# A change to a kernel

A Trainium2 kernel in raw Bass. Each change is traced through the code before it is run; then its result is given, and at the end why.

## The inputs

From the reference program:

~~~python
D_MODEL = 1024
BATCH = 1
SEQ = 512
DEPTH = 1
CHUNK = 64
SUB_CHUNK = 16
HG_DK = 128
HG_HEADS = D_MODEL // HG_DK
HG_DV = D_MODEL // HG_HEADS
HG_FD = HG_HEADS * HG_DK
HG_DI = HG_HEADS * HG_DV
LB_TAIL_LOGIT = 2.0
GM_BLOCK = 128
GM_WIDTH = D_MODEL
GM_GROUPS = 8
GM_CG = GM_WIDTH // GM_GROUPS
D_FF = -(-8 * D_MODEL // (3 * 256)) * 256
IN_WIDTH = 2 * HG_FD + 2 * HG_DI + 2 * GM_WIDTH + 2 * D_MODEL
IN_SPLITS = (HG_FD, 2 * HG_FD, 2 * HG_FD + HG_DI, 2 * HG_FD + 2 * HG_DI,
             2 * HG_FD + 2 * HG_DI + GM_WIDTH, 2 * HG_FD + 2 * HG_DI + 2 * GM_WIDTH,
             2 * HG_FD + 2 * HG_DI + 2 * GM_WIDTH + D_MODEL)
DEEPNORM_ALPHA = (2.0 * DEPTH) ** 0.25
DEEPNORM_BETA = (8.0 * DEPTH) ** -0.25
LN_EPS = 1e-5
RMS_EPS = 1e-6
_first_inputs = first_inputs
_narrow_inputs = first_inputs
DEPTH_2 = 2
HEAD_DIM = 64
ATTN_Q_HEADS = 8
ATTN_KV_HEADS = 2
ATTN_GROUP = ATTN_Q_HEADS // ATTN_KV_HEADS
ATTN_WIDTH = ATTN_Q_HEADS * HEAD_DIM
WINDOW = 128
def setup_inputs(seed=0):
    out = dict(first_inputs(seed))
    for name, value in second_inputs(seed + 1).items():
        if name != "x":
            out[name + "_2"] = value
    return out
def setup_inputs(seed=0):
    import zlib
    import numpy as np
    out = dict(_drawn_inputs(seed))
    spreads = {}
    factors = {'norm1_g_2': 5.833,
     'attn_q_norm_g_2': 200.0,
     'attn_k_norm_g_2': 200.0,
     'attn_sinks_2': 64.0,
     'rwkv_w2_2': 64.0,
     'rwkv_a0_2': 8.0,
     'rwkv_k_k_2': 200.0,
     'rwkv_k_a_2': 8.0,
     'rwkv_lnx_g_2': 200.0,
     'rwkv_lnx_b_2': 200.0,
     'norm2_g_2': 29.341}
    for name, (base, spread) in spreads.items():
        noise = np.random.default_rng([zlib.crc32(name.encode()), seed]).standard_normal(out[name].shape)
        drawn = base * np.exp(spread * noise) if base else spread * noise
        out[name] = jnp.asarray(drawn.astype(out[name].dtype))
    for name, factor in factors.items():
        out[name] = (out[name] * factor).astype(out[name].dtype)
    return out
~~~

## The kernel

This version passes the check below. Parts that the changes do not touch are left out, as marked.

~~~python
from contextlib import ExitStack
import numpy as np
import concourse.bass as bass
from concourse import mybir
F32, F32R = mybir.dt.float32, mybir.dt.float32r
ALU, ACT, AX = mybir.AluOpType, mybir.ActivationFunctionType, mybir.AxisListType
P = 128
T = 512
D = 1024
DT = D // P
FF = 2816
FT = FF // P
# ... lines 13 to 17 left out
BLK = 128
NBLK = T // BLK
PAIRS = 4
ALPHA = 2.0 ** 0.25
RWKV_DECAY = float(np.exp(np.float32(-0.5)))
KB = 256
# ... lines 24 to 30 left out
    at, out = 0, {}
# ... lines 32 to 35 left out
CONST, N_CONST = columns([("ident", 128), ("ones", 128), ("blk1", 128), ("chunk_start", T), ("upper", 64), ("incl", 64),
                          ("lower0", 64), ("level", 6 * 64), ("band", 256),
                          ("dup", 256), ("cd", 4), ("eps", 4)])
TABLE, N_TABLE = columns([("cos", T), ("sin", T), ("dmat", 8 * 128), ("xi", 4 * 128), ("zeta", 4 * 128), ("rot", 128)])
PAR1, N_PAR1 = columns([("c", 8), ("b_ada", 48), ("lb0", 8), ("lb1", 8), ("hg_w", 1), ("gm_w", 8), ("gm_b", 8),
                        ("b_gate", 16), ("ln1_w", 8), ("ln1_b", 8), ("ln2_w", 8), ("ln2_b", 8)])
PAR2, N_PAR2 = columns([("norm1", 8), ("norm2", 8), ("qg", 1), ("kg", 1), ("sinks", 8), ("mu", 14), ("w0", 4), ("a0", 4),
                        ("k_k", 4), ("k_a", 4), ("r_k", 4), ("ln_g", 4), ("ln_b", 4)])
MASKED = -1.0e30
HG = {"ks": 76, "state": 84, "val_t": 88, "kdec_t": 90, "k": 32, "lf": 34, "cum": 36, "qs": 38, "e1": 40, "qi": 42,
      "kdec": 104.5, "st": 106.5, "val": 34, "o": 38, "sq": 32, "rstd": 36}
RP = {"rn": 0, "kk": 8, "kb": 10, "cs": 40, "cx": 42, "ei": 84, "ex": 86, "e": 92, "rk": 94}
# ... lines 48 to 54 stand in the diff
    with ctx:
        def sb(name, cols, dt=F32):
            return ctx.enter_context(nc.sbuf_tensor(name, [P, cols], dt))
        sems = {}
        def sem(name):
            if name not in sems:
                sems[name] = ctx.enter_context(nc.semaphore(name))
            return sems[name]
        FILL = 8 * 128
        w_raw = sb("w_raw", 2 * FILL)
# ... lines 65 to 70 stand in the diff
        par1 = sb("par1", N_PAR1)
        par2 = sb("par2", LAYERS * N_PAR2)
        mod = sb("mod", 48)
        cond = sb("cond", 8)
        lbs = sb("lbs", 16)
        lbt = sb("lbt", 32)
        small = sb("small", 64)
        arena = sb("arena", int(ARENA_KB * KB))
# ... lines 79 to 84 stand in the diff
            if isinstance(at, int):
                return arena[:, lo + at:lo + at + n]
            return arena[:, bass.ds(lo + at, n)]
        def tile(t, n, at):
            return t[:, at:at + n] if isinstance(at, int) else t[:, bass.ds(at, n)]
        def C(name, n, at=0):
            return tile(con, n, CONST[name] + at)
        def TB(name, n, at=0):
            return A(92, n, TABLE[name] + at)
        def P1(name, at=0, n=1):
            return tile(par1, n, PAR1[name] + at)
        def P2(l, name, at=0, n=1):
            return tile(par2, n, l * N_PAR2 + PAR2[name] + at)
        def bank(b, n=512, at=0):
# ... lines 99 to 105 stand in the diff
            return ap.unsqueeze(1).broadcast_to([ap.shape[0], n, ap.shape[1]])
        def each(ap, n):
            return ap.unsqueeze(2).broadcast_to([ap.shape[0], ap.shape[1], n])
        w_loaded = [sem(f"w_loaded{s}") for s in range(2)]
# ... lines 110 to 121 left out
        def _(sp):
# ... lines 123 to 126 left out
            for k in range(2):
                sp.dma_start(A(16 * k, 16 * KB), dram["w_ada"][k]).then_inc(sem(f"ada_in{k}"), 16)
            for f in range(2):
                sp.dma_start(w_raw[:, f * FILL:(f + 1) * FILL], dram["fills"][f]).then_inc(w_loaded[f], 16)
            with sp.Fori(0, 5) as i:
                for k in range(2):
                    sp.wait_ge(sem("ada_used"), 2 * i + k + 1)
                    sp.dma_start(A(16 * k, 16 * KB),
                                 dram["w_ada"][bass.ds(2 * i + k + 2, 1)].rearrange("a p n -> (a p) n")).then_inc(sem(f"ada_in{k}"), 16)
            with sp.Fori(0, FILLS // 2 - 1) as i:
                for s in range(2):
                    sp.wait_ge(lo_ready, 2 * i + s + 1)
                    sp.dma_start(w_raw[:, s * FILL:(s + 1) * FILL],
                                 dram["fills"][bass.ds(2 * i + s + 2, 1)].rearrange("a p n -> (a p) n")).then_inc(w_loaded[s], 16)
# ... lines 141 to 145 left out
        def _(pool):
# ... lines 147 to 158 left out
            with pool.Fori(0, LAYERS) as l:
                f0 = l * FILLS_L + FILLS_1
                lo_parts(f0 + 3, 16)
                pool.wait_ge(sem("rp_done"), l * PAIRS + PAIRS)
# ... lines 163 to 176 left out
        def _(pe):
            mm = nc.tensor.matmul
# ... lines 179 to 235 left out
            def transposes(b, src, n=4):
                for k in range(n):
                    ins = nc.tensor.transpose(bank(b, 128, 128 * k), src(k), C("ident", 128))
                return ins
# ... lines 240 to 252 left out
            with pe.Fori(0, HEADS) as h:
# ... lines 254 to 276 left out
                mm(bank(6), C("ones", 128), hg("sq", T), start=True, stop=True).then_inc(sem("hg_var"), 1)
# ... lines 278 to 306 left out
            with pe.Fori(0, LAYERS) as l:
# ... lines 308 to 316 left out
                for n in range(4):
                    mm(bank(n), A(88, 128, 128 * n)[0:64], A(16, T, 12 * T)[0:64], start=True, stop=True).then_inc(sem("rw_lora"), 1)
                pe.wait_ge(sem("rp_mx"), l + 1)
                for n in range(4):
                    mm(bank(4 + n), A(88, 128, 128 * n)[64:128], A(16, T, 12 * T)[64:128], start=True, stop=True).then_inc(sem("rw_lora"), 1)
                for n in range(4):
                    pe.wait_ge(sem("rw_lev"), 12 * l + n + 1)
                    mm(bank(n), A(88, 128, 512 + 128 * n), A(16, T, 13 * T), start=True, stop=True).then_inc(sem("rw_lora"), 1)
                with pe.Fori(0, PAIRS) as p:
                    pe.wait_ge(sem("rp_rk"), 4 * l + p + 1)
                    mm(bank(5), C("blk1", 128), rp("rk", T), start=True, stop=True).then_inc(sem("rp_bn"), 1)
                with pe.Fori(0, NCH) as c:
# ... lines 329 to 373 left out
                    product(5, ("a", "state"), ("ak", "v_t")).then_inc(sem("rc_w"), 1)
# ... lines 375 to 380 left out
                    for p in pairs:
                        y = bank(7, 64, 64 * p)
                        mm(y, bd("state", p), r(p), start=True, stop=False)
                        mm(y, bd("us", p), rc("rbk", 64, 128 * p), start=False, stop=False)
                        ins = mm(y, bd("v_t", p), rc("rbk", 64, 128 * p + 64), start=False, stop=True)
                    ins.then_inc(sem("rc_y"), 1)
                    product(4, ("b_t", "us"), ("k_t", "v_t")).then_inc(sem("rc_n"), 1)
                pe.wait_ge(sem("rc_st"), (l + 1) * (NCH + 1))
                for h in range(2):
                    for p in (2 * h, 2 * h + 1):
                        ins = mm(bank(4 + p), C("blk1", 128), A(84, T, p * T), start=True, stop=True)
                    ins.then_inc(sem("ro_m"), 1)
                all_out(c0 + 12)
                for h in range(2):
                    pe.wait_ge(sem("ro_s"), 2 * l + h + 1)
                    for p in (2 * h, 2 * h + 1):
                        ins = mm(bank(p), C("blk1", 128), A(100, T, p * T), start=True, stop=True)
# ... lines 398 to 402 left out
                mm(bank(4), C("blk1", 128), at("sq", T), start=True, stop=True).then_inc(sem("ak_ss"), 1)
                transposes(5, lambda k: A(14, 128, 128 * k)).then_inc(sem("av_tr"), 1)
                pe.wait_ge(sem("ak_n"), l + 1)
                for j in range(2):
                    ins = mm(bank(6 + j), C("dup", 128, 128 * j), at("kn", T), start=True, stop=True)
# ... lines 408 to 463 stand in the diff
                gemm(f0 + 72, c0 + 21, 8, ready=sem("mix_lo"), value=8 * l + 16)
                mean_of_squares(2 * l + 1, "rms", lambda t: A(16, T, t * T))
                gemm(f0 + 80, c0 + 23, 44, ready=sem("rms_x"), value=8 * l + 8)
                gemm2816(f0 + 124, c0 + 34, l * FT + 2 * FT)
        @block.scalar
        def _(act):
            fn = nc.scalar.activation
            def hi(f, j):
# ... lines 472 to 474 left out
                fn(w_hi[:, s * FILL:(s + 1) * FILL], w_raw[:, (s % 2) * FILL:(s % 2 + 1) * FILL], ACT.Copy).then_inc(hi_ready, 1)
            def gemm(f, c, n, take=None):
                with act.Fori(0, n // 4) as i:
# ... lines 478 to 485 left out
            def gemm2816(f):
                with act.Fori(0, 2) as i:
# ... lines 488 to 491 left out
            def rstd(name, b, scale, eps, out_ap, done):
                fn(out_ap, bank(b), ACT.Ln, scale=scale, bias=C("eps", 1, eps))
                nc.scalar.drain()
                fn(out_ap, out_ap, ACT.Exp, scale=-0.5).then_inc(sem(done), 1)
            def norm_tail(n, name, eps):
                act.wait_ge(sem(name + "_var"), n + 1)
                rstd(name, 5, 1.0 / D, eps, A(34), name + "_rstd")
            def norm_hi(n, name):
                for q in range(4):
                    act.wait_ge(sem(name + "_u"), 4 * n + q + 1)
                    fn(XH[:, 2 * q * T:(2 * q + 2) * T], A(0, 2 * T, 2 * q * T), ACT.Copy).then_inc(sem(name + "_hi"), 1)
            def layer_norm(n, xc, sq):
                ln_exp_tables()
                for q in range(4):
                    act.wait_ge(sem("ln_xc"), 4 * n + q + 1)
                    fn(sq(2 * q), xc(2 * q), ACT.Square).then_inc(sem("ln_sq"), 1)
                norm_tail(n, "ln", 0)
            def ffn(f, c, n0):
                act.preload_act_table(ACT.Silu)
                with act.Fori(0, FT // 2) as i:
                    for j in range(4):
# ... lines 513 to 515 left out
                        else:
                            act.wait_ge(chunk_out[j], quarter(c) + i + 1)
                            fn(HH[:, bass.ds((2 * i + j // 2) * T, T)], A(105, T, j // 2 * T), ACT.Copy).then_inc(sem("ffn_hi"), 1)
# ... lines 519 to 522 left out
            def first_hi(f):
                act.wait_ge(w_loaded[f % 2], 16 * (f // 2) + 16)
                fn(w_hi[:, f * FILL:(f + 1) * FILL], w_raw[:, (f % 2) * FILL:(f % 2 + 1) * FILL], ACT.Copy).then_inc(hi_ready, 1)
# ... lines 526 to 541 left out
            with act.Fori(0, HEADS) as h:
# ... lines 543 to 556 left out
                fn(hg("val_t", T), bank(5), ACT.Copy).then_inc(sem("hg_tm"), 1)
                act.wait_ge(sem("hg_o"), h + 1)
                fn(hg("sq", T), bank(5), ACT.Square).then_inc(sem("hg_sq"), 1)
# ... lines 560 to 562 left out
                fn(HH[:, bass.ds(h * T, T)], hg("o", T), ACT.Copy).then_inc(sem("hg_hi"), 1)
            act.wait_ge(sem("hg_y"), HEADS)
            act.dma_start(A(32, 8 * 128), dram["gm_ws"]).then_inc(sem("gm_in"), 16)
            act.dma_start(A(36, 8 * 128), dram["gm_bs"].broadcast_to([P, 8 * 128])).then_inc(sem("gm_in"), 16)
# ... lines 567 to 570 left out
            for q in range(4):
                act.wait_ge(sem("ln_xc"), 4 + q + 1)
                fn(A(76, 2 * T, 2 * q * T), A(60, 2 * T, 2 * q * T), ACT.Square).then_inc(sem("ln_sq"), 1)
            act.wait_ge(sem("ln_var"), 2)
            rstd("ln", 5, 1.0 / D, 0, A(105), "ln_rstd")
            with act.Fori(0, 8) as g:
                act.wait_ge(sem("gm_tr"), g + 1)
                fn(A(42), bank(4), ACT.Copy).then_inc(sem("gm_vt"), 1)
# ... lines 579 to 583 left out
            for q in range(4):
                fn(HH[:, 2 * q * T:(2 * q + 2) * T], A(16, 2 * T, 2 * q * T), ACT.Copy).then_inc(sem("gm_hi"), 1)
            def sum_hi(n0):
                def take(i, j):
                    act.wait_ge(sem("mix_sum"), n0 + 4 * i + j + 1)
                    fn(XH[:, bass.ds((4 * i + j) * T, T)], A(60, T, (4 * i + j) * T), ACT.Copy).then_inc(sem("mix_hi"), 1)
# ... lines 590 to 603 left out
            with act.Fori(0, LAYERS) as l:
                f0, c0 = l * FILLS_L + FILLS_1, l * (CHUNKS_L // 4) + CHUNKS_1 // 4
                def rms_norm(k, c):
                    ln_exp_tables()
                    all_out(c)
                    for q in range(4):
                        fn(A(16, 2 * T, 2 * q * T), H[:, 2 * q * T:(2 * q + 2) * T], ACT.Square).then_inc(sem("rms_sq"), 1)
                    norm_tail(2 * l + k, "rms", 1)
                    norm_hi(2 * l + k, "rms")
                def take_at(kb):
                    return lambda i, j, done: fn(A(kb, T, (4 * i + j) * T), bank(j), ACT.Copy).then_inc(done, 1)
                rms_norm(0, c0)
                act.dma_start(A(88, 1024), dram["lora"][bass.ds(l, 1)].rearrange("a p n -> (a p) n")).then_inc(sem("lora_in"), 16)
# ... lines 617 to 625 left out
                fn(rp("rn", 4 * T), rp("rn", 4 * T), ACT.Sqrt).then_inc(sem("rp_rn"), 1)
# ... lines 627 to 636 left out
                with act.Fori(0, PAIRS) as p:
# ... lines 638 to 641 left out
                    fn(rp("ex", T), rp("cx", T), ACT.Exp, scale=-RWKV_DECAY).then_inc(sem("rp_e"), 1)
                act.preload_act_table(ACT.Sigmoid)
                with act.Fori(0, NCH) as c:
                    n = l * NCH + c + 1
                    def take(j):
                        act.wait_ge(fill_done, f0 + 16 + 4 * c + j + 1)
                        fn(rc("spill", T, T * j), bank(j), ACT.Copy if j == 3 else ACT.Sigmoid).then_inc(chunk_out[j], 1)
                        hi(f0 + 16 + 4 * c, j)
                        act.wait_ge(chunk_out[j], c0 + 4 + c + 1)
                        act.dma_start(scratch[bass.ds(l * 32 + 8 * j + c, 1)].rearrange("a p n -> (a p) n"),
                                      rc("spill", T, T * j)).then_inc(spilled[j], 16)
# ... lines 653 to 655 left out
                    fn(rc("v_t", T), bank(7), ACT.Copy).then_inc(sem("rc_trc"), 1)
                    for v in range(1, 6):
                        act.wait_ge(sem("rc_p"), 5 * n - 5 + v)
                        fn(rc("p", T), bank(5), ACT.Copy).then_inc(sem("rc_pc"), 1)
# ... lines 660 to 663 left out
                    fn(rc("p", T), bank(5), ACT.Copy).then_inc(sem("rc_wc"), 1)
                    act.wait_ge(sem("rc_u"), n)
                    fn(rc("us", T), bank(6), ACT.Copy).then_inc(sem("rc_uc"), 1)
                    take(3)
                    act.wait_ge(sem("rc_y"), n)
                    fn(A(84, 4 * T).rearrange("p (a t) -> p a t", a=PAIRS)[:, :, bass.ds(c * CHUNK, CHUNK)],
                       chunks(bank(7, 256)), ACT.Copy).then_inc(sem("rc_yc"), 1)
                    for j in range(4):
                        act.wait_ge(spilled[j], 16 * n)
                def from_scratch(dst, tile, tiles, done):
                    act.dma_start(dst.rearrange("p (a n) -> p a n", n=T),
                                  scratch[bass.ds(l * 32 + tile, tiles)].rearrange("a p n -> p a n")).then_inc(sem(done), 16)
# ... lines 676 to 679 left out
                for h in range(2):
                    act.wait_ge(sem("ro_c"), 2 * l + h + 1)
                    fn(two_pairs(100, h), two_pairs(92, h), ACT.Square).then_inc(sem("ro_s"), 1)
                for h in range(2):
                    act.wait_ge(sem("ro_v"), 2 * l + h + 1)
                    fn(two_pairs(24, h), bank(2 * h, 2 * T), ACT.Ln, scale=1.0 / 64, bias=C("eps", 1, 2))
                    nc.scalar.drain()
                    fn(two_pairs(24, h), two_pairs(24, h), ACT.Exp, scale=-0.5).then_inc(sem("ro_r"), 1)
                for h in range(2):
                    act.wait_ge(sem("ro_y"), 2 * l + h + 1)
                    fn(HH[:, 2 * h * T:(2 * h + 2) * T], two_pairs(92, h), ACT.Copy).then_inc(sem("ro_h"), 1)
                act.wait_ge(sem("ro_l"), 2 * l + 2)
                act.dma_start(A(92, N_TABLE), dram["table"]).then_inc(sem("table_in"), 16)
# ... lines 693 to 695 left out
                from_scratch(A(60, 4 * T), 28, 4, "rq_in")
# ... lines 697 to 701 left out
                fn(at("sq", T), A(12), ACT.Square).then_inc(sem("ak_sq"), 1)
                act.wait_ge(sem("ak_ss"), l + 1)
                rstd("ak", 4, 1.0 / 64, 1, at("rs", T), "ak_rs")
                act.wait_ge(sem("av_tr"), l + 1)
                fn(at("vt", T), bank(5), ACT.Copy)
                act.wait_ge(sem("ak_dup"), l + 1)
# ... lines 708 to 736 stand in the diff
                from_scratch(A(68, 8 * T), 0, 8, "gate_a_in")
                from_scratch(A(84, 8 * T), 16, 8, "gate_c_in")
                gemm512(f0 + 64)
                gemm512(f0 + 68)
                for j in range(8):
                    act.wait_ge(sem("mix_sum"), 16 * l + 16 + j + 1)
                    fn(XH[:, j * T:(j + 1) * T], A(16, T, j * T), ACT.Copy).then_inc(sem("mix_hi"), 1)
# ... lines 744 to 748 left out
        def _(dve):
            tt, ts, stt, cp = nc.vector.tensor_tensor, nc.vector.tensor_scalar, nc.vector.scalar_tensor_tensor, nc.vector.tensor_copy
            def drain():
                nc.vector.drain()
            def lo(dst, src, hi_part):
# ... lines 754 to 757 left out
            def norm_lo(n, name):
                for q in range(4):
                    dve.wait_ge(sem(name + "_hi"), 4 * n + q + 1)
                    s = slice(2 * q * T, (2 * q + 2) * T)
                    lo(XL[:, s], A(0, 2 * T, 2 * q * T), XH[:, s]).then_inc(sem(name + "_x"), 1)
            def layer_norm(n, src, xc, rs, scale, bias, dst, done):
                dve.wait_ge(sem("ln_sum"), n + 1)
                for q in range(4):
                    stt(chunks(xc(2 * q, 2), T), bc(bank(4), 2), -1.0 / D, chunks(src(2 * q, 2), T), ALU.mult, ALU.add).then_inc(sem("ln_xc"), 1)
                dve.wait_ge(sem("ln_rstd"), n + 1)
                for q in range(4):
                    tt(chunks(xc(2 * q, 2), T), chunks(xc(2 * q, 2), T), bc(rs, 2), ALU.mult)
                drain()
                for t in range(DT):
                    ins = ts(dst(t, 1), xc(t, 1), scale(t), bias(t), ALU.mult, ALU.add)
                    if t % 2:
                        ins.then_inc(sem(done), 1)
            def ffn(f, c, n0):
                with dve.Fori(0, FT // 2) as i:
                    for j in (1, 3):
# ... lines 778 to 783 left out
                        lo(HL[:, at_], A(105, T, k * T), HH[:, at_]).then_inc(sem("ffn_lo"), 1)
            def residual(f, c, n, step, scale=None):
                with dve.Fori(0, 2) as i:
                    for j in range(4):
                        dve.wait_ge(fill_done, f + step * (4 * i + j + 1))
                        h = H[:, bass.ds((4 * i + j) * T, T)]
                        if scale:
                            stt(h, bank(j), scale(4 * i + j), h, ALU.mult, ALU.add).then_inc(chunk_out[j], 1)
                        else:
                            tt(h, bank(j), h, ALU.add).then_inc(chunk_out[j], 1)
# ... lines 794 to 824 left out
            with dve.Fori(0, HEADS) as h:
# ... lines 826 to 828 left out
                ts(hg("k", T), hg("lf", T), -1.0, 1.0, ALU.mult, ALU.add).then_inc(sem("hg_f"), 1)
# ... lines 830 to 837 left out
                tt(chunks(hg("kdec", T)), each(last, CHUNK), chunks(hg("cum", T)), ALU.subtract).then_inc(sem("hg_ex"), 1)
# ... lines 839 to 849 left out
                cp(hg("val", T), A(60, T, h * T)).then_inc(sem("hg_q"), 1)
# ... lines 851 to 868 left out
                stt(hg("o", T), hg("o", T), P1("hg_w"), A(16, T, h * T), ALU.mult, ALU.mult).then_inc(sem("hg_out"), 1)
                dve.wait_ge(sem("hg_hi"), h + 1)
                lo(HL[:, bass.ds(h * T, T)], hg("o", T), HH[:, bass.ds(h * T, T)]).then_inc(sem("hg_y"), 1)
            dve.wait_ge(sem("gm_in"), 32)
            nc.vector.memset(chunks(A(32, 1024), 128)[64:128, :, 0:64], 0.0).then_inc(sem("gm_mask"), 1)
            all_out(48)
            layer_norm(1, at_kb(60), at_kb(60), A(105), lambda t: P1("gm_w", t), lambda t: P1("gm_b", t), at_kb(60), "ln_h")
            with dve.Fori(0, 8) as g:
                drain()
                cp(A(40), A(60, T, g * T)).then_inc(sem("gm_vs"), 1)
# ... lines 879 to 888 left out
            for q in range(4):
                dve.wait_ge(sem("gm_hi"), q + 1)
                s = slice(2 * q * T, (2 * q + 2) * T)
                lo(HL[:, s], A(16, 2 * T, 2 * q * T), HH[:, s]).then_inc(sem("gm_lo"), 1)
            all_out(72)
            with dve.Fori(0, 2) as i:
                for j in range(4):
# ... lines 896 to 899 left out
                    tt(A(60, T, k), A(60, T, k), A(76, T, k), ALU.add).then_inc(sem("mix_sum"), 1)
                for j in range(4):
                    k = (4 * i + j) * T
                    dve.wait_ge(sem("mix_hi"), 4 * i + j + 1)
                    lo(XL[:, bass.ds(k, T)], A(60, T, k), XH[:, bass.ds(k, T)]).then_inc(sem("mix_lo"), 1)
# ... lines 905 to 914 left out
            with dve.Fori(0, LAYERS) as l:
# ... lines 916 to 925 left out
                def shift(t, j, done):
# ... lines 927 to 931 left out
                    stt(z, d, P2(l, "mu", t), z, ALU.mult, ALU.add).then_inc(sem("rw_mix"), 1)
# ... lines 933 to 939 left out
                ts(rp("rn", 4 * T), bank(4, 4 * T), 1e-24, None, ALU.max).then_inc(sem("rp_mx"), 1)
                dve.wait_ge(sem("rp_rn"), l + 1)
                nc.vector.reciprocal(rp("rn", 4 * T), rp("rn", 4 * T))
                with dve.Fori(0, PAIRS) as p:
# ... lines 944 to 950 left out
                    tt(rp("cx", T), rp("cs", T), SG, ALU.subtract).then_inc(sem("rp_cs"), 1)
# ... lines 952 to 958 left out
                    stt(rp("rk", T), R, P2(l, "r_k", p), AA, ALU.mult, ALU.mult).then_inc(sem("rp_rk"), 1)
# ... lines 960 to 969 left out
                nc.vector.memset(rc("state", 512), 0.0).then_inc(sem("rc_st"), 1)
                with dve.Fori(0, NCH) as c:
# ... lines 972 to 981 left out
                    level(rc("rbk", 512), 7, C("incl", 64)).then_inc(sem("rc_out"), 1)
# ... lines 983 to 986 left out
                    for v in range(1, 6):
                        if v < 5:
                            level(rc(f"al{(v + 1) % 2}", 512), 4, C("level", 64, 64 * (v + 1)))
                            dve.wait_ge(sem("rc_d"), 4 * n - 4 + v)
                            tt(rc("t", 512), rc("t", 512), bank(6), ALU.add).then_inc(sem("rc_al"), 1)
                        dve.wait_ge(sem("rc_e"), 5 * n - 5 + v)
                        tt(rc("u", 512), rc("u", 512), bank(7), ALU.add).then_inc(sem("rc_uu"), 1)
                    dve.wait_ge(sem("rc_n"), n)
                    tt(rc("state", 512), rc("state", 512), bank(4), ALU.add)
                    drain()
                    dve.wait_ge(sem("rc_yc"), n)
                    el = chunks(rc("el", 32), 8)[:, :, bass.ds(c, 1)].broadcast_to([P, PAIRS, 128])
                    tt(chunks(rc("state", 512), 128), chunks(rc("state", 512), 128), el, ALU.mult).then_inc(sem("rc_st"), 1)
                two_pairs = lambda kb, h: A(kb, 2 * T, 2 * h * T)
                for h in range(2):
                    dve.wait_ge(sem("ro_m"), 2 * l + h + 1)
                    stt(two_pairs(92, h), bank(4 + 2 * h, 2 * T), -1.0 / 64, two_pairs(84, h), ALU.mult, ALU.add).then_inc(sem("ro_c"), 1)
                for h in range(2):
# ... lines 1005 to 1008 left out
                    for p in (2 * h, 2 * h + 1):
                        ts(A(92, T, p * T), A(92, T, p * T), P2(l, "ln_g", p), P2(l, "ln_b", p), ALU.mult, ALU.add)
                    drain()
                    tt(y, y, two_pairs(16, h), ALU.add)
                    drain()
                    tt(y, y, two_pairs(52, h), ALU.mult).then_inc(sem("ro_y"), 1)
                for h in range(2):
                    dve.wait_ge(sem("ro_h"), 2 * l + h + 1)
                    s = slice(2 * h * T, (2 * h + 2) * T)
                    lo(HL[:, s], two_pairs(92, h), HH[:, s]).then_inc(sem("ro_l"), 1)
                def gated(f, c, gate, first, h0):
                    for j in range(8):
# ... lines 1021 to 1027 left out
                        else:
                            tt(g, bank(j % 4), g, ALU.mult).then_inc(chunk_out[j % 4], 1)
                            drain()
                            tt(m, m, g, ALU.add).then_inc(sem("mix_sum"), 1)
                dve.wait_ge(sem("ro_h"), 2 * l + 2)
                dve.wait_ge(sem("gate_b_in"), 16 * l + 16)
                gated(f0 + 48, c0 + 12, 60, True, 0)
                all_out(c0 + 17)
# ... lines 1036 to 1059 stand in the diff
                            nc.vector.reciprocal(small[:, 36:40], small[:, 32:36])
# ... lines 1061 to 1103 stand in the diff
                dve.wait_ge(sem("at_yh"), 2 * l + 2)
                lo(HL[:, 4 * T:8 * T], A(60, 4 * T), HH[:, 4 * T:8 * T]).then_inc(sem("at_y"), 1)
                dve.wait_ge(sem("gate_a_in"), 16 * l + 16)
                gated(f0 + 64, c0 + 17, 68, False, 4)
                dve.wait_ge(sem("gate_c_in"), 16 * l + 16)
                gated(f0 + 68, c0 + 19, 84, False, 8)
                for j in range(8):
                    dve.wait_ge(sem("mix_hi"), 8 * l + 8 + j + 1)
                    lo(XL[:, j * T:(j + 1) * T], A(16, T, j * T), XH[:, j * T:(j + 1) * T]).then_inc(sem("mix_lo"), 1)
# ... lines 1113 to 1116 left out
def columns_of(v):
    return v.reshape(-1, P).T
def shape_constants():
    con = np.zeros((P, N_CONST), np.float32)
    def put(name, a):
        con[:, CONST[name]:CONST[name] + a.shape[1]] = a
    r = np.arange(P)
    half, i64 = r % 64, np.arange(64)
    put("ident", np.eye(P))
    put("ones", np.ones((P, P)))
    put("blk1", (r[:, None] // 64 == r[None, :] // 64))
    put("chunk_start", np.broadcast_to(np.arange(T)[None] % CHUNK != 0, (P, T)))
# ... lines 1129 to 1136 left out
    put("band", np.where(seen, 0.0, MASKED))
    put("dup", np.concatenate([r[:, None] == 64 * j + half[None] for j in range(2)], axis=1))
    put("eps", np.broadcast_to(np.float32([[1e-5, 1e-6, 64e-5, 0.0]]), (P, 4)))
    table = np.zeros((P, N_TABLE), np.float32)
    def put_t(name, a):
        table[:, TABLE[name]:TABLE[name] + a.shape[1]] = a
    inv = np.float32(1.0) / np.power(np.float32(10000.0), np.arange(32, dtype=np.float32) * np.float32(2.0) / np.float32(64))
    angle = np.arange(T, dtype=np.float32)[None] * inv[r % 32][:, None].astype(np.float32)
    put_t("cos", np.cos(angle))
# ... lines 1146 to 1154 left out
    rot = np.zeros((P, P))
# ... lines 1156 to 1159 left out
def kernel(**inputs):
# ... lines 1161 to 1173 left out
        out, at = [], [0] * len(parts)
# ... lines 1175 to 1195 left out
    con, table = shape_constants()
# ... lines 1197 to 1223 left out
~~~

## The check

Each version is built for the chip and then run in the instruction-level simulator with its race detector on. The run must end, and the outputs must be finite and agree with the reference within bounds. A version can fail by a data race, a semaphore race, a deadlock, NaN or inf, wrong values, a read of memory that it has not written, or a refusal by the build. The simulator fills memory that was never written with NaN and refuses most reads of bytes that still belong to an earlier tile.

## Change 1, to the kernel above

~~~diff
--- before.py
+++ after.py
@@ -48,7 +48,7 @@
 RC = {"a": 0, "b": 2, "k": 4, "v": 6, "ak": 8, "b_t": 10, "k_t": 40, "v_t": 42, "u": 44, "t": 46, "p": 48, "us": 50,
       "state": 92, "al0": 94, "al1": 96, "rbk": 98, "el": 100, "spill": 101}
 AT = {"sq": 0, "rs": 2, "kn": 4, "vt": 6, "kd": 8, "sc": 40, "pb": 44, "pt": 48, "kj": 104.5, "qs": 106.5, "vj": 108.5}
-RT = {"qr": 0, "kr": 2, "qx": 4, "kz": 6, "vs": 8, "t1": 10, "t2": 12, "rs": 14, "kz_t": 40, "v_t": 42, "st": 44, "state": 48, "sq": 50}
+RT = {"qr": 0, "kr": 2, "qx": 4, "kz": 6, "vs": 8, "t1": 10, "t2": 12, "rs": 14, "kz_t": 16, "v_t": 18, "st": 20, "state": 24, "sq": 26}
 ARENA_KB = 109.5
 def build(nc, dram, out, scratch):
     ctx = ExitStack()
@@ -65,6 +65,7 @@
         w_hi = sb("w_hi", 4 * FILL, F32R)
         w_lo = sb("w_lo", 4 * FILL, F32R)
         H = sb("H", DT * T)
+        x_at = nc.sbuf_base
         XH = sb("XH", DT * T, F32R)
         XL = sb("XL", DT * T, F32R)
         con = sb("con", N_CONST)
@@ -79,6 +80,7 @@
         arena_at = nc.sbuf_base - int(ARENA_KB * KB) * 4
         HH = nc.alloc_sbuf_tensor_at("HH", [P, FT * T], F32R, offset=arena_at)
         HL = nc.alloc_sbuf_tensor_at("HL", [P, FT * T], F32R, offset=arena_at + 4 * FT * T)
+        X32 = nc.alloc_sbuf_tensor_at("X32", [P, 2 * DT * T], F32, offset=x_at)
         psum = ctx.enter_context(nc.psum_tensor("psum", [P, 8 * 512], F32))
         def A(kb, n=T, at=0):
             lo = int(kb * KB)
@@ -99,7 +101,10 @@
             return psum[:, 512 * b + at:512 * b + at + n]
         def region(table):
             return lambda name, n, at=0: A(table[name], n, at)
-        hg, rp, rc, at, rt = (region(table) for table in (HG, RP, RC, AT, RT))
+        hg, rp, rc, at = (region(table) for table in (HG, RP, RC, AT))
+        def rt(name, n, at=0):
+            lo = RT[name] * KB + at
+            return X32[:, lo:lo + n]
         def chunks(ap, c=CHUNK):
             return ap.rearrange("p (a c) -> p a c", c=c)
         def bc(ap, n):
@@ -408,56 +413,63 @@
                 ins.then_inc(sem("ak_dup"), 1)
                 with pe.Fori(0, PAIRS) as p:
                     n = l * PAIRS + p
-                    pe.wait_ge(sem("at_sq"), n + 1)
-                    mm(bank(4), C("blk1", 128), at("sq", T), start=True, stop=True).then_inc(sem("at_ss"), 1)
-                    pe.wait_ge(sem("at_q"), n + 1)
-                    for hh in range(2):
-                        r = slice(64 * hh, 64 * hh + 64)
+                    halves = (slice(0, 64), slice(64, 128))
+                    def scores(hh):
                         for b in range(NBLK):
                             k0, k1 = max(0, BLK * (b - 1)), BLK * (b + 1)
-                            ins = mm(bank(4 + 2 * hh, k1 - k0, 256 * b + 256 - (k1 - k0)), at("qs", 128, 128 * b)[r],
-                                     at("kj", k1 - k0, k0)[r], start=True, stop=True)
+                            ins = mm(bank(4, k1 - k0, 256 * b + 256 - (k1 - k0)), at("qs", 128, 128 * b)[halves[hh]],
+                                     at("kj", k1 - k0, k0)[halves[hh]], start=True, stop=True)
                         ins.then_inc(sem("at_sc"), 1)
-                    for hh in range(2):
-                        pe.wait_ge(sem("at_pn"), 2 * n + hh + 1)
+                    def probs_t(hh):
                         for s in range(1, 8):
-                            ins = nc.tensor.transpose(bank(0, 128, 128 * s), at("pb", 128, 128 * s), C("ident", 128))
+                            ins = nc.tensor.transpose(bank(6 - 2 * hh, 128, 128 * s), at("pb", 128, 128 * s), C("ident", 128))
                         ins.then_inc(sem("at_pt"), 1)
-                        pe.wait_ge(sem("at_ptc"), 2 * n + hh + 1)
+                    def weighted(hh):
                         for b in range(NBLK):
-                            o = psum[64 * hh:64 * hh + 64, 1024 + 128 * b:1024 + 128 * b + 128]
+                            o = bank(6, 128, 128 * b)[halves[hh]]
                             if b:
                                 mm(o, at("vj", 64, 64 * (b - 1)), at("pt", 128, 256 * b), start=True, stop=False)
                             ins = mm(o, at("vj", 64, 64 * b), at("pt", 128, 256 * b + 128), start=b == 0, stop=True)
                         ins.then_inc(sem("at_o"), 1)
-                with pe.Fori(0, PAIRS) as p:
-                    n = l * PAIRS + p
                     pe.wait_ge(sem("table_in"), 16 * l + 16)
                     pe.wait_ge(sem("rq_in"), 16 * l + 16)
+                    pe.wait_ge(sem("at_sq"), n + 1)
+                    mm(bank(7), C("blk1", 128), at("sq", T), start=True, stop=True).then_inc(sem("at_ss"), 1)
                     pe.wait_ge(sem("rt_in"), n + 1)
-                    mm(bank(4), TB("rot", 128), A(60, T, p * T), start=True, stop=True)
-                    mm(bank(5), TB("rot", 128), A(68, T, p * T), start=True, stop=True).then_inc(sem("rt_rot"), 1)
+                    mm(bank(0), TB("rot", 128), A(60, T, p * T), start=True, stop=True)
+                    mm(bank(1), TB("rot", 128), A(68, T, p * T), start=True, stop=True).then_inc(sem("rt_rot"), 1)
+                    pe.wait_ge(sem("at_q"), n + 1)
+                    scores(0)
                     pe.wait_ge(sem("rt_qk"), n + 1)
-                    transposes(6, lambda k: rt("kz", 128, 128 * k))
-                    transposes(7, lambda k: rt("vs", 128, 128 * k)).then_inc(sem("rt_tr"), 1)
+                    transposes(2, lambda k: rt("kz", 128, 128 * k))
+                    transposes(3, lambda k: rt("vs", 128, 128 * k)).then_inc(sem("rt_tr"), 1)
                     for hh in range(2):
-                        r = slice(64 * hh, 64 * hh + 64)
                         for b in range(NBLK):
-                            ins = mm(bank(4 + hh, 128, 128 * b), rt("kr", 128, 128 * b)[r], rt("qr", 128, 128 * b)[r], start=True, stop=True)
+                            ins = mm(bank(hh, 128, 128 * b), rt("kr", 128, 128 * b)[halves[hh]], rt("qr", 128, 128 * b)[halves[hh]], start=True, stop=True)
                     ins.then_inc(sem("rt_sc"), 1)
+                    pe.wait_ge(sem("at_m"), 2 * n + 1)
+                    scores(1)
                     pe.wait_ge(sem("rt_tm"), n + 1)
                     for b in range(NBLK - 1):
-                        ins = mm(bank(7, 128, 128 * b), rt("kz_t", 128, 128 * b), rt("v_t", 128, 128 * b), start=True, stop=True)
+                        ins = mm(bank(3, 128, 128 * b), rt("kz_t", 128, 128 * b), rt("v_t", 128, 128 * b), start=True, stop=True)
                     ins.then_inc(sem("rt_kv"), 1)
+                    pe.wait_ge(sem("at_pn"), 2 * n + 1)
+                    probs_t(0)
                     pe.wait_ge(sem("rt_r"), n + 1)
                     for b in range(NBLK):
-                        mm(bank(6, 128, 128 * b), rt("state", 128, 128 * b), rt("qx", 128, 128 * b), start=True, stop=False)
+                        mm(bank(2, 128, 128 * b), rt("state", 128, 128 * b), rt("qx", 128, 128 * b), start=True, stop=False)
                         for hh in range(2):
-                            ins = mm(psum[64 * hh:64 * hh + 64, 512 * 6 + 128 * b:512 * 6 + 128 * b + 128],
-                                     rt("v_t", 64, 128 * b + 64 * hh), rt("st", 128, 512 * hh + 128 * b), start=False, stop=True)
+                            ins = mm(bank(2, 128, 128 * b)[halves[hh]], rt("v_t", 64, 128 * b + 64 * hh), rt("st", 128, 512 * hh + 128 * b),
+                                     start=False, stop=True)
                     ins.then_inc(sem("rt_o"), 1)
+                    pe.wait_ge(sem("at_ptc"), 2 * n + 1)
+                    weighted(0)
                     pe.wait_ge(sem("rt_sq"), n + 1)
-                    mm(bank(4), C("blk1", 128), rt("sq", T), start=True, stop=True).then_inc(sem("rt_var"), 1)
+                    mm(bank(0), C("blk1", 128), rt("sq", T), start=True, stop=True).then_inc(sem("rt_var"), 1)
+                    pe.wait_ge(sem("at_pn"), 2 * n + 2)
+                    probs_t(1)
+                    pe.wait_ge(sem("at_ptc"), 2 * n + 2)
+                    weighted(1)
                 pe.wait_ge(sem("at_y"), 2 * l + 2)
                 gemm512(f0 + 64, c0 + 17, 0)
                 gemm512(f0 + 68, c0 + 19, 4)
@@ -708,29 +720,33 @@
                 fn(at("kd", 2 * T), bank(6, 2 * T), ACT.Copy).then_inc(sem("ak_kv"), 1)
                 with act.Fori(0, PAIRS) as p:
                     n = l * PAIRS + p
-                    act.wait_ge(sem("at_in"), n + 1)
-                    fn(at("sq", T), A(52, T, p * T), ACT.Square).then_inc(sem("at_sq"), 1)
-                    act.wait_ge(sem("at_ss"), n + 1)
-                    rstd("at", 4, 1.0 / 64, 1, at("rs", T), "at_rs")
-                    for hh in range(2):
+                    def exps(hh):
                         act.wait_ge(sem("at_m"), 2 * n + hh + 1)
                         for b in range(NBLK):
                             fn(at("pb", 256, 256 * b), at("sc", 256, 256 * b), ACT.Exp, bias=small[:, b:b + 1], accum_out=small[:, 8 + b:9 + b])
                         fn(small[:, 16:20], small[:, 0:4], ACT.Exp, bias=P2(l, "sinks", 2 * p + hh)).then_inc(sem("at_p"), 1)
+                    def probs_out(hh):
                         act.wait_ge(sem("at_pt"), 2 * n + hh + 1)
-                        fn(at("pt", 896, 128), bank(0, 896, 128), ACT.Copy).then_inc(sem("at_ptc"), 1)
+                        fn(at("pt", 896, 128), bank(6 - 2 * hh, 896, 128), ACT.Copy).then_inc(sem("at_ptc"), 1)
+                    act.wait_ge(sem("at_in"), n + 1)
+                    fn(at("sq", T), A(52, T, p * T), ACT.Square).then_inc(sem("at_sq"), 1)
+                    act.wait_ge(sem("at_ss"), n + 1)
+                    rstd("at", 7, 1.0 / 64, 1, at("rs", T), "at_rs")
+                    act.wait_ge(sem("rt_tr"), n + 1)
+                    fn(rt("kz_t", T), bank(2), ACT.Copy)
+                    fn(rt("v_t", T), bank(3), ACT.Copy).then_inc(sem("rt_tm"), 1)
+                    exps(0)
+                    probs_out(0)
+                    act.wait_ge(sem("rt_o"), n + 1)
+                    fn(rt("sq", T), bank(2), ACT.Square).then_inc(sem("rt_sq"), 1)
+                    exps(1)
+                    act.wait_ge(sem("rt_var"), n + 1)
+                    rstd("rt", 0, 1.0 / 64, 1, rt("rs", T), "rt_rs")
+                    probs_out(1)
                     act.wait_ge(sem("at_o"), 2 * n + 2)
                     fn(small[:, 60:61], small[:, 60:61], ACT.Copy)
-                    fn(A(52, T, p * T), bank(2), ACT.Copy).then_inc(sem("at_ao"), 1)
-                with act.Fori(0, PAIRS) as p:
-                    n = l * PAIRS + p
-                    act.wait_ge(sem("rt_tr"), n + 1)
-                    fn(rt("kz_t", T), bank(6), ACT.Copy)
-                    fn(rt("v_t", T), bank(7), ACT.Copy).then_inc(sem("rt_tm"), 1)
-                    act.wait_ge(sem("rt_o"), n + 1)
-                    fn(rt("sq", T), bank(6), ACT.Square).then_inc(sem("rt_sq"), 1)
-                    act.wait_ge(sem("rt_var"), n + 1)
-                    rstd("rt", 4, 1.0 / 64, 1, rt("rs", T), "rt_rs")
+                    fn(A(52, T, p * T), bank(6), ACT.Copy).then_inc(sem("at_ao"), 1)
+                act.wait_ge(sem("at_ao"), l * PAIRS + PAIRS)
                 fn(HH[:, 0:4 * T], A(52, 4 * T), ACT.Copy).then_inc(sem("at_yh"), 1)
                 act.wait_ge(sem("rt_done"), l * PAIRS + PAIRS)
                 fn(HH[:, 4 * T:8 * T], A(60, 4 * T), ACT.Copy).then_inc(sem("at_yh"), 1)
@@ -1036,24 +1052,20 @@
                 dve.wait_ge(sem("ak_rs"), l + 1)
                 stt(at("kn", T), A(12), P2(l, "kg"), at("rs", T), ALU.mult, ALU.mult).then_inc(sem("ak_n"), 1)
                 nc.vector.memset(at("sc", 128), MASKED)
+                nc.vector.memset(rt("state", 128), 0.0)
                 with dve.Fori(0, 2) as j:
                     with dve.Fori(0, 2) as i:
                         n = l * PAIRS + 2 * j + i
                         p = 2 * j + i
-                        dve.wait_ge(sem("ak_kv"), l + 1)
-                        cp(at("kj", T), at("kd", T, j * T))
-                        cp(chunks(at("vj", 256)), chunks(at("vt", T), 128)[:, :, bass.ds(64 * j, 64)]).then_inc(sem("at_in"), 1)
-                        dve.wait_ge(sem("at_rs"), n + 1)
-                        stt(at("qs", T), A(52, T, p * T), P2(l, "qg"), at("rs", T), ALU.mult, ALU.mult).then_inc(sem("at_q"), 1)
-                        for hh in range(2):
+                        def scores(hh):
                             dve.wait_ge(sem("at_sc"), 2 * n + hh + 1)
-                            b = 4 + 2 * hh
-                            stt(at("sc", 128, 128), bank(b, 128, 128), 0.125, C("band", 128, 128), ALU.mult, ALU.add)
-                            stt(chunks(at("sc", 768, 256), 256), chunks(bank(b, 768, 256), 256), 0.125, bc(C("band", 256), 3), ALU.mult, ALU.add)
+                            stt(at("sc", 128, 128), bank(4, 128, 128), 0.125, C("band", 128, 128), ALU.mult, ALU.add)
+                            stt(chunks(at("sc", 768, 256), 256), chunks(bank(4, 768, 256), 256), 0.125, bc(C("band", 256), 3), ALU.mult, ALU.add)
                             drain()
                             nc.vector.reduce_max(small[:, 24:28], chunks(at("sc", 1024), 256), AX.X)
                             drain()
                             ts(small[:, 0:4], small[:, 24:28], P2(l, "sinks", 2 * p + hh), -1.0, ALU.max, ALU.mult).then_inc(sem("at_m"), 1)
+                        def normalise(hh):
                             dve.wait_ge(sem("at_p"), 2 * n + hh + 1)
                             tt(small[:, 32:36], small[:, 8:12], small[:, 16:20], ALU.add)
                             drain()
@@ -1061,43 +1073,48 @@
                             drain()
                             pb = chunks(at("pb", 1024), 256)
                             tt(pb, pb, each(small[:, 36:40], 256), ALU.mult).then_inc(sem("at_pn"), 1)
-                            dve.wait_ge(sem("at_ptc"), 2 * n + hh + 1)
+                        q, k = A(60, T, p * T), A(68, T, p * T)
+                        drain()
+                        dve.wait_ge(sem("ak_kv"), l + 1)
+                        dve.wait_ge(sem("table_in"), 16 * l + 16)
+                        dve.wait_ge(sem("rq_in"), 16 * l + 16)
+                        cp(at("kj", T), at("kd", T, j * T))
+                        cp(chunks(at("vj", 256)), chunks(at("vt", T), 128)[:, :, bass.ds(64 * j, 64)]).then_inc(sem("at_in"), 1)
+                        cp(rt("vs", T), A(76, T, p * T)).then_inc(sem("rt_in"), 1)
+                        tt(rt("qr", T), q, TB("cos", T), ALU.mult)
+                        stt(rt("kr", T), k, 0.125, TB("cos", T), ALU.mult, ALU.mult)
+                        dve.wait_ge(sem("at_rs"), n + 1)
+                        stt(at("qs", T), A(52, T, p * T), P2(l, "qg"), at("rs", T), ALU.mult, ALU.mult).then_inc(sem("at_q"), 1)
+                        dve.wait_ge(sem("rt_rot"), n + 1)
+                        tt(rt("t1", T), bank(0), TB("sin", T), ALU.mult)
+                        stt(rt("t2", T), bank(1), 0.125, TB("sin", T), ALU.mult, ALU.mult)
+                        drain()
+                        tt(rt("qr", T), rt("qr", T), rt("t1", T), ALU.add)
+                        tt(rt("kr", T), rt("kr", T), rt("t2", T), ALU.add)
+                        drain()
+                        tt(chunks(rt("qx", T), 128), chunks(rt("qr", T), 128), bc(TB("xi", 128, 128 * p), 4), ALU.mult)
+                        tt(chunks(rt("kz", T), 128), chunks(rt("kr", T), 128), bc(TB("zeta", 128, 128 * p), 4), ALU.mult).then_inc(sem("rt_qk"), 1)
+                        scores(0)
+                        dve.wait_ge(sem("rt_sc"), n + 1)
+                        for hh in range(2):
+                            tt(chunks(rt("st", T, T * hh), 128), chunks(bank(hh), 128), bc(TB("dmat", 128, 128 * (2 * p + hh)), 4), ALU.mult)
+                        dve.wait_ge(sem("rt_kv"), n + 1)
+                        tt(chunks(rt("t1", 384), 128), chunks(bank(3, 384), 128), bc(C("blk1", 128), 3), ALU.mult)
+                        drain()
+                        for b in range(NBLK - 1):
+                            ins = stt(rt("state", 128, 128 * b + 128), rt("state", 128, 128 * b), C("cd", 1, p), rt("t1", 128, 128 * b), ALU.mult, ALU.add)
+                            if b < NBLK - 2:
+                                drain()
+                        ins.then_inc(sem("rt_r"), 1)
+                        normalise(0)
+                        scores(1)
+                        dve.wait_ge(sem("rt_rs"), n + 1)
+                        tt(rt("t2", T), bank(2), rt("rs", T), ALU.mult)
+                        drain()
+                        tt(q, rt("t2", T), A(84, T, p * T), ALU.mult).then_inc(sem("rt_done"), 1)
+                        normalise(1)
                         dve.wait_ge(sem("at_o"), 2 * n + 2)
                 dve.wait_ge(sem("at_ao"), l * PAIRS + PAIRS)
-                nc.vector.memset(rt("state", 128), 0.0)
-                with dve.Fori(0, PAIRS) as p:
-                    n = l * PAIRS + p + 1
-                    drain()
-                    dve.wait_ge(sem("table_in"), 16 * l + 16)
-                    dve.wait_ge(sem("rq_in"), 16 * l + 16)
-                    cp(rt("vs", T), A(76, T, p * T)).then_inc(sem("rt_in"), 1)
-                    q, k = A(60, T, p * T), A(68, T, p * T)
-                    tt(rt("qr", T), q, TB("cos", T), ALU.mult)
-                    stt(rt("kr", T), k, 0.125, TB("cos", T), ALU.mult, ALU.mult)
-                    dve.wait_ge(sem("rt_rot"), n)
-                    tt(rt("t1", T), bank(4), TB("sin", T), ALU.mult)
-                    stt(rt("t2", T), bank(5), 0.125, TB("sin", T), ALU.mult, ALU.mult)
-                    drain()
-                    tt(rt("qr", T), rt("qr", T), rt("t1", T), ALU.add)
-                    tt(rt("kr", T), rt("kr", T), rt("t2", T), ALU.add)
-                    drain()
-                    tt(chunks(rt("qx", T), 128), chunks(rt("qr", T), 128), bc(TB("xi", 128, 128 * p), 4), ALU.mult)
-                    tt(chunks(rt("kz", T), 128), chunks(rt("kr", T), 128), bc(TB("zeta", 128, 128 * p), 4), ALU.mult).then_inc(sem("rt_qk"), 1)
-                    dve.wait_ge(sem("rt_sc"), n)
-                    for hh in range(2):
-                        tt(chunks(rt("st", T, T * hh), 128), chunks(bank(4 + hh), 128), bc(TB("dmat", 128, 128 * (2 * p + hh)), 4), ALU.mult)
-                    dve.wait_ge(sem("rt_kv"), n)
-                    tt(chunks(rt("t1", 384), 128), chunks(bank(7, 384), 128), bc(C("blk1", 128), 3), ALU.mult)
-                    drain()
-                    for b in range(NBLK - 1):
-                        ins = stt(rt("state", 128, 128 * b + 128), rt("state", 128, 128 * b), C("cd", 1, p), rt("t1", 128, 128 * b), ALU.mult, ALU.add)
-                        if b < NBLK - 2:
-                            drain()
-                    ins.then_inc(sem("rt_r"), 1)
-                    dve.wait_ge(sem("rt_rs"), n)
-                    tt(rt("t2", T), bank(6), rt("rs", T), ALU.mult)
-                    drain()
-                    tt(q, rt("t2", T), A(84, T, p * T), ALU.mult).then_inc(sem("rt_done"), 1)
                 dve.wait_ge(sem("at_yh"), 2 * l + 1)
                 lo(HL[:, 0:4 * T], A(52, 4 * T), HH[:, 0:4 * T]).then_inc(sem("at_y"), 1)
                 drain()
~~~

### Trace

1. Hunks in order.
- RT: `kz_t`, `v_t`, `st`, `state`, `sq` move to KB offsets 16, 18, 20, 24, 26.
- `x_at` is taken before `XH`. `X32` is an F32 alias of 2*DT*T columns there, and `rt` now indexes it.
- PE: the attention and retention loops are merged, with banks renumbered. Attention uses 4/5 for scores, 6/7 and 4/5 for transposed probabilities, 6 for output and 7 for `at_ss`. Retention uses 0 to 3.
- ACT: the same merge, with `exps` and `probs_out`, plus a wait on `at_ao`.
- DVE: the same merge inside the nested j, i loop. The `state` memset moves up and the DVE wait on `at_ptc` goes.

2. Does the alias fit? XH and XL are 4096 columns of 4 bytes each, so 32 KiB together. KB is 256 columns. The last RT entry, `sq` at 26, takes 512 columns and ends at 28. `st` takes 1024 columns, 20 to 24. `state` takes 24 to 26, `rs` 14 to 16 and `kz_t` 16 to 18. Nothing overlaps and all is inside 32. `arena_at` uses `nc.sbuf_base` as the next free address in the same way, so `x_at` is the start of XH, and no additional bytes are taken.

3. Is XH or XL still being read when `nc.vector.memset(rt("state", 128), 0.0)` runs? That line follows DVE's `all_out(c0 + 17)`, which covers every output chunk up to the gemms before f0+64. The later `gemm512(f0 + 64)` and `gemm512(f0 + 68)` are fed from HH/HL, as their `at_y` wait shows. An evacuated chunk means its matmuls have finished reading. The body of `all_out` is left out, but its argument here is the chunk count per bank. The next XH write is `mix_hi`, behind `mix_sum` from the last `gated`, far after all rt reads. Both ends are closed.

4. Arena regions. AT holds 0 to 12, 40 to 52 and 104.5 to 109.5. A(52), A(60), A(68), A(76) and A(84) hold the streams, and TABLE is 3200 columns from 92 to 104.5. With rt gone from the arena, running both parts at once shares none of these. The old rt offsets 0 to 16 and 40 to 52 would have collided with `sq`, `kn`, `sc` and `pb`; they are now elsewhere.

5. Waits on loads: DVE waits `ak_kv`, `table_in` and `rq_in` before reading q, k, v and the table. PE waits `table_in` and `rq_in` at the top. Of these, `table_in` and `rq_in` are the waits the old retention loop carried. Lines 693 to 701 are left out.

6. Deadlock, for n=0.
- DVE posts `at_in` and `rt_in`. ACT posts `at_sq`, PE posts `at_ss`, and ACT posts `at_rs` and then waits `rt_tr`.
- PE does the rotation and waits `at_q`. DVE posts `at_q` after `at_rs`, waits `rt_rot` and posts `rt_qk`.
- PE has done `scores(0)` (`at_sc`=1), then posts `rt_tr` and `rt_sc`, and waits `at_m`>=1. DVE `scores(0)` gives it. PE `scores(1)` gives `at_sc`=2.
- ACT posts `rt_tm`, and PE posts `rt_kv`. DVE posts `rt_r`. ACT `exps(0)` posts `at_p`=1. DVE `normalise(0)` posts `at_pn`=1.
- PE `probs_t(0)`, then `rt_o`. ACT `probs_out(0)` posts `at_ptc`=1, then `rt_sq`. PE `weighted(0)`, then `rt_var`.
- DVE `scores(1)` posts `at_m`=2. ACT `exps(1)`, then `rt_rs`. DVE posts `rt_done`, then `normalise(1)` gives `at_pn`=2. PE `probs_t(1)`, ACT `at_ptc`=2, PE `at_o`=2, ACT `at_ao`=1.

Every wait is met by something issued earlier. For n=1 and n=3 the thresholds shift by 2 and 1 in step, with two increments per trip on the hh semaphores and one on the others.

7. Banks 4/5. PE `scores(1)` overwrites what DVE `scores(0)` read: closed by `pe.wait_ge(sem("at_m"), 2 * n + 1)`. `probs_t(1)` overwrites after `at_pn` 2n+2, which DVE posts after its `scores(1)` reads. The next trip's `scores(0)` waits `at_q`, which needs `at_rs` from ACT, posted after `probs_out(1)`.

8. Banks 6/7. ACT reads `at_ss` in bank 7 before `at_rs`, and `probs_t(0)` comes much later. `weighted(0)` writes bank 6 partitions 0 to 63 only after `at_ptc` 2n+1. Does `weighted(1)` with start=True destroy the first half? The Trainium skill's PSUM page says a first matmul clears bits, not data, over the quadrants it writes, and here those are 64 to 127. Each b pair is finished before the next start, so no open group is cut. In the following trip bank 6 is rewritten after `at_pn`, which lies behind the ACT copy to A(52) and the following `at_sq`.

9. Banks 0/1: the rotation is read by DVE before `rt_qk`. The scores are then written and read before `rt_r`. `rt_var` in bank 0 follows `rt_sq`, itself behind `rt_o` and `rt_r`. The next rotation follows `at_sq`, posted by ACT after its Ln on bank 0. Banks 2/3: ACT copies before `rt_tm`; `rt_kv` writes 3 afterwards; `rt_o` writes 2 after `rt_tm` and `rt_r`. ACT squares bank 2, and DVE reads it only after `rt_rs`. The next transposes into 2/3 follow `rt_qk`. No two engines meet in a bank.

10. SBUF reuse inside a trip.
- `sc`: DVE `scores(1)` follows `normalise(0)`, whose `at_p` wait closes the ACT reads of `sc` and `small[:, 0:4]`.
- `small[:, 8:12]` and 16:20: `exps(1)` waits `at_m` 2n+2, after `normalise(0)` read them.
- `pb`: ACT passed `at_pt` 2n+1 before `exps(1)`.
- `pt`: `probs_out(1)` waits `at_pt` 2n+2, issued on PE after `weighted(0)`. The TensorE page states that matmuls complete in program order, so `at_pt` 2n+2 covers `weighted(0)`'s reads of `pt`; the removed DVE wait on `at_ptc` is not missed, since PE itself waits `at_ptc` 2n+1 before `weighted(0)`.
- `kj`, `vj`, `qs`: the closing wait on `at_o` 2n+2 covers them.
- `qx`, `st` and `state` are rewritten after `rt_rs`, hence after `rt_o`.

11. Same-engine reads on DVE: `qr` and `kr` reads come after a drain, as do the reads of `t1`, `t2`, the state chain and the final product. `small` chains keep their drains. The trip starts with a drain. On ACT, `rstd` drains between Ln and Exp, and the added `at_ao` wait orders the A(52) copies before `fn(HH[:, 0:4 * T], ...)`.

12. The tail. HH[0:4T] covers arena 0 to 8, with `sq`, `rs`, `kn`, `vt` all finished by `at_o`. HH[4T:8T] covers `kd`, after `rt_done`. HL[0:4T] covers 44 to 52, `pb` and `pt`, after `at_yh` and `at_ao`. The `gate_a` and `gate_c` loads go over k, v, the gate and the table only after `rt_done` reaches 4 per layer.

13. Operands: `rt` takes integer offsets only, and every call gives integers. `bank(6, 128, 128 * b)[halves[hh]]` yields 64 partitions, matching M=64. `C("cd", 1, p)` and the table slices take the expression p=2*j+i, a kind already used in `A(52, T, p * T)`. The remaining unknown is register pressure from more expressions in the nested loop.

14. Weighing: no fault is found. The riskiest new access is the rt use of XH/XL bytes, closed by DVE's `all_out(c0 + 17)` before the memset and its order before `rt_in`. Next is the `pt` rewrite, closed by `at_pt` 2n+2. The forecast is a pass, with a small remainder for hidden lines.

Verdict before the run: it passes the check (chance of passing: 84 in 100).

### Result

The version passed the check.

## Why change 1 passed

A near version failed with a data race:

~~~text
RaceCondition: Single-core race (core 0)
READ(arena) without proper synchronization with prior op WRITE(arena) which is Activation instruction #834, but this READ is only synchronized with Activation instructions through #832.
Prior Instruction I-5401 : ACT Activation out=[dt.float32@arena_set:R[Activation_tmp_5343][[28032, 128], [1, 512]]] in=[dt.float32@psum_set+3072:[[4096, 128], [1, 512]], 0, 1, 0] func=ActivationFunctionType.Copy  update:S[at_ao]++1
Current Instruction I-5404 : ACT Activation out=[dt.float32r@HH_49_set:[[11264, 128], [1, 2048]]] in=[dt.float32@arena_set+13312:[[28032, 128], [1, 2048]], 0, 1, 0] func=ActivationFunctionType.Copy  update:S[at_yh]++1
~~~

From that version to this one:

~~~diff
--- before.py
+++ after.py
@@ -747,4 +747,5 @@
                     fn(small[:, 60:61], small[:, 60:61], ACT.Copy)
                     fn(A(52, T, p * T), bank(6), ACT.Copy).then_inc(sem("at_ao"), 1)
+                act.wait_ge(sem("at_ao"), l * PAIRS + PAIRS)
                 fn(HH[:, 0:4 * T], A(52, 4 * T), ACT.Copy).then_inc(sem("at_yh"), 1)
                 act.wait_ge(sem("rt_done"), l * PAIRS + PAIRS)
~~~

The easiest place to break is the hand-over after the merged loop. ACT writes `fn(A(52, T, p * T), bank(6), ACT.Copy)` and then itself reads the region in `fn(HH[:, 0:4 * T], A(52, 4 * T), ACT.Copy)`. In the passing version `act.wait_ge(sem("at_ao"), l * PAIRS + PAIRS)` stands between them.

The near version lacked only that line. The message names exactly this pair: I-5401 reads `psum_set+3072` (bank 6, 6*512) and updates `at_ao`. I-5404 reads `arena_set+13312` (52*256) for 2048 columns and updates `at_yh`. ACT was synchronized only through #832, while the write is #834.

The deciding rule, from the message, is that issue order on one engine does not order a write before a later read. The Trainium skill's VectorE page agrees, giving a stale ScalarE accumulator output read by the next op; whether this pair would read stale data on a chip is not run.

Before the change no such wait was needed. DVE's `dve.wait_ge(sem("at_ao"), l * PAIRS + PAIRS)` preceded the retention loop, so `rt_in`, `rt_qk` and then PE's `rt_tr` carried the ordering back to ACT. Merging the loops puts every `rt_tr` wait ahead of its trip's copy, which removes that chain for the last copy.

The trace in hindsight. The forecast was right. Step 11 decided it: it names the added `at_ao` wait as what "orders the A(52) copies before" the HH copy, the pair in the near version's message. It did not show that the old order came through DVE's wait and `rt_tr`, and step 14 ranked the XH/XL alias as riskier. One detail is false: step 5 says lines 693 to 701 are left out, but line 696, `from_scratch(A(60, 4 * T), 28, 4, "rq_in")`, is printed. Step 3 rested on the left-out body of `all_out`, and step 5 on left-out lines after the table load. The pass settles for the simulator the alias, the bank reuse and step 13's register doubt; the chip is not run.

To carry over. When two loops are merged, check each read after the loop of data the same engine wrote in it: the wait chain that brought that write's completion back through another engine may have lain in the second loop.
